# Adaptively normed gated convolution and token-mixing block with product-key expert layer

A Trainium2 kernel in Tile, and a series of changes to it. Each change is traced through the code, then its result is given.

The kernel runs 1024 tokens through three blocks of `front`. Weights arrive as `raw` tiles, are split into `whi` and `wlo` parts, and feed three-term matmuls in `product`, beside a 31-tap convolution and a token mixing that uses the `ws` and `tg` tables. Expert routing then fills a gate table in DRAM: the first `NDD` token tiles by accumulating indirect DMAs into `g_a`, the next `NOH` by one-hot matmuls that ScalarE evacuates through `st` tiles into `g_b`. A planner, `Plan`, keeps modelled engine clocks and steps Python generators in order of modelled time, and this fixes the order in which the code writes its instructions. Tile slots, derived dependencies and a few manual ones order the engines.

## The inputs

The reference program's inputs, by name, type and shape:

~~~text
x: float32 [1, 1024, 1024]
c: float32 [1, 1024]
w_ada: float32 [1, 1024, 6144]
b_ada: float32 [1, 6144]
g_norm1: float32 [1, 1024]
w_in: float32 [1, 1024, 6144]
conv_dw_w: float32 [1, 31, 1024]
conv_dw_b: float32 [1, 1024]
conv_ln_g: float32 [1, 1024]
conv_ln_b: float32 [1, 1024]
w_conv_out: float32 [1, 1024, 1024]
sgu_ln_g: float32 [1, 1024]
sgu_ln_b: float32 [1, 1024]
w_spatial: float32 [1, 8, 128, 128]
b_spatial: float32 [1, 8, 128]
w_sgu_out: float32 [1, 1024, 1024]
w_out: float32 [1, 1024, 1024]
g_norm2: float32 [1, 1024]
w_query: float32 [1, 1024, 2048]
sub_keys: float32 [1, 8, 2, 128, 128]
expert_u: float32 [1, 16384, 1024]
expert_v: float32 [1, 16384, 1024]
g_final: float32 [1024]
~~~

## The kernel

This version passes the check below. Parts that the changes do not touch are left out, as marked.

~~~python
from contextlib import ExitStack
import concourse.bass as bass
import concourse.tile as tile
from concourse import mybir
from concourse.masks import make_identity
F32 = mybir.dt.float32
F32R = mybir.dt.float32r
BF16 = mybir.dt.bfloat16
I32 = mybir.dt.int32
U32 = mybir.dt.uint32
AF = mybir.ActivationFunctionType
OP = mybir.AluOpType
AX = mybir.AxisListType
P = 128
D = 1024
J = D // P
T = 1024
EPS = 1e-6
CW = 31
H = 8
K = 16
NEG = -3.0e38
NDT = 5
NA = T // P - NDT
NB = NDT * P
PIECE = NB // 2
BLOCKS = [(0,3),(3,2),(5,3)]
NDD = 3
TC = 32
NCH = NB // TC
ZW, ZN = 128, 16
NST = 5
NRAW = 2
NSO = 2
NPG = 3
NOH = NDT - NDD
NTK = 4
GI = 4
PATTERN = "rpprp" * 2
PRE = 4
NK = 6
NGB = 6
NZ = 4
NPT = 4
LEAD = 1.0
DLEAD = 0.3
DLAG = 1.0
def size(ap):
    n = 1
    for s in ap.shape[1:]:
        n *= s
    return n
class Plan:
    LAT = {"pe": 0.62, "dve": 0.15, "act": 0.2, "pool": 0.08, "dma": 0.9}
    def __init__(self, nc):
        self.nc = nc
        self.t = {"pe": 0.0, "dve": 0.0, "act": 0.0, "pool": 0.0, "dma": 0.0, "sp": 0.0}
        self.regs, self.rings = {}, {}
        self.bg, self.tasks, self.epoch = [], [], 0
        self.table = 0
        self.lead = LEAD
        self.late = False
    @property
    def now(self):
        return self.t["pe"]
    def _rec(self, ap):
        tl = ap.tensor
        r = self.regs.get(ap.name)
        if r is None:
            base = 0.0
            tag = getattr(tl, "tag", None)
            if tag is not None:
                ring = self.rings.setdefault(tag, [])
                ring.append(ap.name)
# ... lines 75 to 81 left out
    def _span(ap):
        dims = list(ap.ap)
        if ap.tensor.shape[0] == P and dims[0][0] >= 1 and len(dims) > 1:
            dims = dims[1:]
            lo = ap.offset % max(1, ap.ap[0][0])
        else:
            lo = ap.offset
        return lo, lo + sum((c - 1) * s for s, c in dims) + 1
    def ready(self, ap, eng=None, write=False):
        base, w, r = self._rec(ap)
        lo, hi = self._span(ap)
        t = base
        for d in ((w, r) if write else (w,)):
            for (a, b, e), x in d.items():
                if x > t and a < hi and lo < b and not (e == eng and (write or e == "pe")):
                    t = x
        return t
    def op(self, eng, cost, outs, ins):
        t = self.t[eng]
        who = "dma" if eng == "sp" else eng
        for ap in ins:
            t = max(t, self.ready(ap, eng))
        for ap in outs:
            t = max(t, self.ready(ap, who, True))
        self.t[eng] = end = t + cost
        if eng == "sp":
            self.t["dma"] = end = max(end + 0.65, self.t["dma"]) + self.xfer
            eng = "dma"
        x = end + self.LAT[eng]
        for ap in ins:
            r = self._rec(ap)[2]
            r[self._span(ap) + (eng,)] = x
        for ap in outs:
            _, w, r = self._rec(ap)
            lo, hi = self._span(ap)
            for d in (w, r):
                for k in [k for k in d if lo <= k[0] and k[1] <= hi]:
                    del d[k]
            w[(lo, hi, eng)] = x
        return x
    def mm(self, ps, w, x, start, stop):
# ... lines 123 to 131 left out
    def tr(self, ps, x, ident):
        self.nc.tensor.transpose(ps, x, ident)
        return self.op("pe", 0.11, [ps], [x])
    def _v(self, outs, ins, n, f=1.0):
        return self.op("dve", (n * f + 67) / 960, outs, ins)
    def tt(self, out, a, b, op, f=1.0):
        self.nc.vector.tensor_tensor(out=out, in0=a, in1=b, op=op)
        return self._v([out], [a, b], size(out), f)
    def ts(self, out, a, s1, s2, op0, op1=None, f=0.5):
        if op1 is None:
            self.nc.vector.tensor_scalar(out, a, s1, s2, op0=op0)
        else:
            self.nc.vector.tensor_scalar(out, a, s1, s2, op0=op0, op1=op1)
        aps = [s for s in (s1, s2) if hasattr(s, "tensor")]
        return self.op("dve", (size(out) * f + 67) / 960 + 0.061 * len(aps), [out], [a] + aps)
    def stt(self, out, a, s, b, op0, op1, accum_out=None):
        kw = {} if accum_out is None else {"accum_out": accum_out}
        self.nc.vector.scalar_tensor_tensor(out, a, s, b, op0=op0, op1=op1, **kw)
        aps = [s] if hasattr(s, "tensor") else []
        return self.op("dve", (size(out) + 67) / 960 + 0.061 * len(aps) + 0.083 * len(kw), [out] + list(kw.values()), [a, b] + aps)
    def vcopy(self, out, a):
        self.nc.vector.tensor_copy(out, a)
        return self._v([out], [a], size(out), 0.5)
    def recip(self, x):
        self.nc.vector.reciprocal(x, x)
        return self._v([x], [x], size(x) * 4)
    def reduce(self, out, x, axis=AX.X):
        self.nc.vector.tensor_reduce(out=out, in_=x, op=OP.add, axis=axis)
        return self._v([out], [x], size(x))
    def act(self, out, a, func, accum_out=None, **kw):
        aps = [kw[k] for k in ("bias", "scale") if hasattr(kw.get(k), "tensor")]
        if accum_out is not None:
# ... lines 164 to 169 left out
        return self.op("act", (size(out) + 235) / 1200 + 0.093 * len(aps) + 1.3 * load,
                       [out] + ([] if accum_out is None else [accum_out]), [a] + aps)
    def acopy(self, out, a):
        self.nc.scalar.copy(out, a)
        return self.op("act", (size(out) + 235) / 1200, [out], [a])
    def ew(self, out, a, b, op):
        return self.tt(out, a, b, op)
    def sub(self, out, a, b):
        return self.tt(out, a, b, OP.subtract)
    def split(self, hi, lo, x):
        yield self.ready(x)
        yield self.acopy(hi, x)
        yield self.sub(lo, x, hi.bitcast(F32))
    def gathered(self, out, idx):
        t = self.op("pool", 1.43, [out], [idx])
        self.t["dma"] = max(t + 0.6, self.t["dma"]) + 1.456
        w = self._rec(out)[1]
        for k in w:
            w[k] = self.t["dma"] + self.LAT["dma"]
    def store(self, out, src):
        if not self.late:
            return self.load(out, src)
        self.nc.gpsimd.dma_start(out, src)
        x = self.op("pool", 1.0, [], [src])
        self.t["dma"] = x = max(x + 0.65, self.t["dma"]) + size(src) * 4 * src.shape[0] / 360e3
        self._rec(src)[2][self._span(src) + ("dma",)] = x + self.LAT["dma"]
        self._rec(out)[1][self._span(out) + ("dma",)] = x + self.LAT["dma"]
    def load(self, out, src):
        self.last = self.nc.sync.dma_start(out, src)
        self.xfer = size(out) * 4 * out.shape[0] / 360e3
        ok = lambda x: hasattr(x.tensor, "tag_meta")
        return self.op("sp", 0.45, [out] if ok(out) else [], [src] if ok(src) else [])
    def add(self, gen, urgent=False, free=False):
        g = [gen, 0.0, False, -1 if free else 0 if urgent else 1]
        self.bg.append(g)
        return g
    def task(self, gen):
        g = [gen, 0.0, True, self.epoch]
        self.tasks.append(g)
        self.step(g)
        return g
    def step(self, g):
        if not self.alive(g) or g[0].gi_running:
            return
        r = next(g[0], "end")
        if r == "end":
            (self.tasks if g[2] else self.bg).remove(g)
        else:
            g[1] = r or 0.0
# ... lines 219 to 235 left out
    def alive(self, g):
        return g in (self.tasks if g[2] else self.bg)
    def drain(self, gs, also=()):
        while any(self.alive(g) for g in gs):
# ... lines 240 to 245 left out
            if before == self.t:
                rest = [x for x in self.tasks if x not in gs and not x[0].gi_running]
                if rest:
                    self.step(min(rest, key=lambda g: g[1]))
    def flush(self, age=0):
        self.drain([g for g in self.tasks if g[3] <= self.epoch - age and g[3] >= 0])
def build(ctx, tc, I, O):
    nc = tc.nc
# ... lines 254 to 256 left out
    dram = ctx.enter_context(tc.tile_pool(name="dram", bufs=1, space=bass.MemoryType.DRAM))
    rows_d = dram.tile([4, D], F32, name="rows_d")
    h1_d = dram.tile([T, D], F32, name="h1_d")
    n2_d = dram.tile([T - NB, D], F32, name="n2_d")
    n2t_d = dram.tile([P, J, NB], F32, name="n2t_d")
    sc_d = dram.tile([T, 16 * P], F32, name="sc_d")
    NCA = NDD * P // TC
    g_a = dram.tile([NCA, P, P * TC], F32, name="g_a")
    g_b = dram.tile([NCH - NCA, P, P * TC], F32, name="g_b")
    g_1 = g_a.rearrange("c p (x o) -> (c p x) o", o=1)
    e_d = dram.tile([NA, P, P], I32, name="e_d")
    ga_d = dram.tile([NA, P, P], F32, name="ga_d")
    cst = ctx.enter_context(tc.tile_pool(name="cst", bufs=1))
    ident = cst.tile([P, P], F32, name="ident")
    make_identity(nc, ident)
    eps = cst.tile([P, 1], F32, name="eps")
    nc.vector.memset(eps, EPS)
    io16 = cst.tile([P, K, K], BF16, name="io16")
    nc.gpsimd.iota(io16, pattern=[[1, K], [0, K]], base=0, channel_multiplier=0,
                   allow_small_or_imprecise_dtypes=True)
    iorep = cst.tile([P, P, NTK], BF16, name="iorep")
    nc.gpsimd.iota(iorep, pattern=[[1, P], [0, NTK]], base=0, channel_multiplier=0,
                   allow_small_or_imprecise_dtypes=True)
    tok = cst.tile([P, NDD], F32, name="tok")
    nc.gpsimd.iota(tok[:, 0:1], pattern=[[0, 1]], base=0, channel_multiplier=1,
                   allow_small_or_imprecise_dtypes=True)
    for c in range(1, P // TC):
        nc.vector.tensor_scalar(tok[c * TC:(c + 1) * TC, 0:1], tok[c * TC:(c + 1) * TC, 0:1],
                                float(c * (P * P * TC - TC)), None, op0=OP.add)
    for t in range(1, NDD):
        nc.vector.tensor_scalar(tok[:, t:t + 1], tok[:, 0:1], float(t * P * P * P), None, op0=OP.add)
    stored = set()
    def route(rp, t, dst):
        vals = rp.tile([P, H, 2, K], F32, name="vals", tag="vals")
        idx = rp.tile([P, H, 2, K], U32, name="idx", tag="idx")
# ... lines 292 to 305 left out
        def fetch(q):
            while (t, q) not in stored:
                yield pl.now + 1.0
            sc = rp.tile([P, 4, P], F32, name="sc", tag="sc", bufs=2)
            pl.load(sc, sc_d[t * P:(t + 1) * P, q * 512:(q + 1) * 512].rearrange("t (a b) -> t a b", a=4))
            scs.append(sc)
# ... lines 312 to 322 left out
        idb = rp.tile([P, H, 2, K], BF16, name="idb", tag="idb")
        pl.vcopy(idb, idx)
        cand = rp.tile([P, H, 64], F32, name="cand", tag="sc", bufs=2)
# ... lines 326 to 332 left out
        s = rp.tile([P, H, K], F32, name="s", tag="s")
        pos = rp.tile([P, H, K], U32, name="pos", tag="pos")
# ... lines 335 to 338 left out
        ta = rp.tile([P, H, K], U32, name="ta", tag="ta")
        tb = rp.tile([P, H, K], U32, name="tb", tag="tb")
        r1 = rp.tile([P, H, K], F32, name="r1", tag="r1")
        r2 = rp.tile([P, H, K], F32, name="r2", tag="r2")
# ... lines 343 to 347 left out
        t2 = rp.tile([P, H, K], F32, name="t2", tag="ta")
# ... lines 349 to 355 left out
        for p, r, o in ((0, r1, i1f), (1, r2, i2f)):
            rb = rp.tile([P, H, K], BF16, name="rb", tag="tb")
            pl.vcopy(rb, r)
            shp = [P, H // 2, K, K]
            for q in range(2):
                hs = slice(q * H // 2, (q + 1) * H // 2)
                oh = rp.tile(shp, BF16, name="oh", tag="sc", bufs=2)
# ... lines 363 to 370 left out
        m = rp.tile([P, H], F32, name="m", tag="m")
# ... lines 372 to 376 left out
        z = rp.tile([P, H], F32, name="z", tag="zs")
# ... lines 378 to 380 left out
    class Scatter:
        NQ = P // NTK
        def __init__(self, sb, psp):
            self.sb, self.psp = sb, psp
            self.routed, self.tiles, self.pgs, self.evacd = [], [], {}, 0
            self.so, self.made = [], 0
            self.gens = [pl.add(self.prepare(), free=True), pl.add(self.produce()),
                         pl.add(self.multiply(), free=True), pl.add(self.evacuate(), free=True)]
        def prepare(self):
            for t in range(NDD, NDT):
# ... lines 391 to 394 left out
                gT = self.sb.tile([P, P], F32, name="gT", tag="gT")
                iB = self.sb.tile([P, 2, P], BF16, name="iB", tag="iB")
                gB = self.sb.tile([P, 3, P], BF16, name="gB", tag="gB")
                pg = self.psp.tile([P, 512], F32, name="pg", tag="pg")
                for a, x in enumerate(r):
                    pl.tr(pg[:, a * P:(a + 1) * P], x, ident)
                pl.acopy(gT, pg[:, 0:P])
                pl.acopy(iB.rearrange("p a b -> p (a b)"), pg[:, P:3 * P])
                yield pl.acopy(gB[:, 0, :], gT)
                for i in (1, 2):
                    yield pl.tt(gT, gT, gB[:, i - 1, :], OP.subtract)
                    yield pl.acopy(gB[:, i, :], gT)
                self.tiles.append((gB, iB))
        def onehots(self, n):
            gB, iB = self.tiles[0]
            q = n % self.NQ
            sl = slice(q * NTK, (q + 1) * NTK)
            o1 = self.sb.tile([P, P, NTK], BF16, name="o1", tag="o1", bufs=2)
            o2 = self.sb.tile([P, P, NTK], BF16, name="o2", tag="o2", bufs=2)
            yield max([pl.ready(x, None, True) for x in (o1, o2)] + [pl.ready(iB), pl.ready(gB)])
            for a, o in enumerate((o1, o2)):
                pl.tt(o, iorep, iB[:, a, sl].unsqueeze(1).to_broadcast([P, P, NTK]), OP.is_equal, 0.5)
            return o1, o2, gB[:, :, sl]
        def scaled(self, o1, o2, g):
            so = self.sb.tile([P, 3, P, NTK], BF16, name="so", tag="so", bufs=NSO)
            yield max(pl.ready(o1), pl.ready(so, None, True))
            shp = [P, 3, P, NTK]
            pl.tt(so, o1.unsqueeze(1).to_broadcast(shp), g.unsqueeze(2).to_broadcast(shp), OP.mult, 0.5)
            return o2, so
        def produce(self):
            n, last = 0, None
            while n < NOH * self.NQ or last:
                if last:
                    while len(self.so) > 1:
                        yield pl.now + 0.2
                    r = yield from self.scaled(*last)
                    self.so.append(r)
                    last = None
                    if n % self.NQ == 0:
                        self.tiles.pop(0)
                if self.tiles:
                    last = yield from self.onehots(n)
                    n += 1
                    self.made = n
                else:
                    yield pl.now + 0.3
        def multiply(self):
            for n in range(NOH * self.NQ):
                while not self.so or n - self.evacd > NPG - 1:
                    yield pl.now + 0.1
                o2, so = self.so.pop(0)
                pg = self.psp.tile([P, 512], F32, name="pg", tag="pg").rearrange("p (t i) -> p t i", t=NTK)
                yield max(pl.ready(so), pl.ready(pg, None, True))
                for v in range(NTK):
                    for a in range(3):
                        pl.mm(pg[:, v, :], o2[:, :, v], so[:, a, :, v], a == 0, a == 2)
                self.pgs[n] = pg
        def evacuate(self):
            nq = TC // NTK
            for n in range(NOH * self.NQ):
                ch, q = divmod(n + NDD * self.NQ, nq)
                if q == 0:
                    sts = [self.sb.tile([P, P // 4, TC], F32, name="st", tag="st", bufs=NST) for _ in range(4)]
                while n not in self.pgs:
                    yield pl.now + 0.2
                pg = self.pgs.pop(n)
                yield pl.ready(pg)
                for a, st in enumerate(sts):
                    dst = st[:, :, q * NTK:(q + 1) * NTK].rearrange("p i t -> p t i")
                    if q == 0:
                        yield pl.ready(dst, None, True)
                    pl.acopy(dst, pg[:, :, a * 32:(a + 1) * 32])
                    if q == nq - 1:
                        yield pl.ready(dst)
                        pl.store(g_b[ch - NCA][:, a * 32 * TC:(a + 1) * 32 * TC], st.rearrange("p i t -> p (i t)"))
                self.evacd = n + 1
    SYNC = mybir.DependencyInfo(mybir.DependencyClass.Sync, mybir.DependencyReason.DATA)
    zeroed, heads = [], []
    def zeros(zt):
        for c in range(NCA):
            for x in range(0, P * TC, ZN * ZW):
                yield max(pl.now, pl.t["dma"])
                pl.load(g_a[c][:, x:x + ZN * ZW].rearrange("p (a b) -> p a b", a=ZN),
                        zt.unsqueeze(1).to_broadcast([P, ZN, ZW]))
                yield pl.now + 4.0
        zeroed.append(1)
    def scatter(gate, at):
        while not zeroed:
            yield pl.now + 2.0
        yield max(pl.ready(at), pl.ready(gate))
        before = []
        for h in range(H):
            now = []
            for k in range(h * K, (h + 1) * K):
                nc.gpsimd.nop()
                i = nc.gpsimd.indirect_dma_start(
                    out=g_1, out_offset=bass.IndirectOffsetOnAxis(ap=at[:, k:k + 1], axis=0),
                    in_=gate[:, k:k + 1], in_offset=None, compute_op=OP.add).ins
                tc.declare_no_dep(i, group="sc", keep=before, reason="other tokens, or other experts")
                for o in before:
                    tc.add_manual_dep(i, o.name, SYNC, reason="sums of gates")
                tc.add_to_no_dep_group("sc", i)
                pl.op("pool", 2.0, [], [gate, at])
                now.append(i)
            before = now
            yield max(pl.now, pl.t["pool"] - 30.0)
        heads.append(before)
    def fence():
        x = rp.tile([P, 1], F32, name="fence", tag="fence")
        i = nc.gpsimd.memset(x, 0.0).ins
        for hs in heads:
            for o in hs:
                tc.add_manual_dep(i, o.name, SYNC, reason="sums of gates")
        return i
    rp = ctx.enter_context(tc.tile_pool(name="rp", bufs=1))
    fctx = ExitStack()
    ap1 = fctx.enter_context(tc.tile_pool(name="ap1", bufs=1))
    ap = fctx.enter_context(tc.tile_pool(name="ap", bufs=1))
    fc = fctx.enter_context(tc.tile_pool(name="fc", bufs=1))
    wp = fctx.enter_context(tc.tile_pool(name="wp", bufs=2))
    tp = fctx.enter_context(tc.tile_pool(name="tp", bufs=4))
    sctx = ExitStack()
    gsb = sctx.enter_context(tc.tile_pool(name="gsb", bufs=1, side="right"))
    psp = fctx.enter_context(tc.tile_pool(name="psp", bufs=8 - NPG, space=bass.MemoryType.PSUM))
    pgp = sctx.enter_context(tc.tile_pool(name="pgp", bufs=NPG, side="right", space=bass.MemoryType.PSUM))
    def psum():
        return psp.tile([P, 512], F32, name="ps", tag="ps")
    def cload(name, shape):
        t_ = fc.tile(shape, F32, name=name)
        pl.load(t_, I[name])
        return t_
    def flat(w):
        return w.rearrange("p j c -> p (j c)")
    def weights():
        def w_v():
            for cb in range(2):
                for jq in range(4):
                    yield flat(I["w_v"][cb, jq])
        yield from w_v()
        for b in range(len(BLOCKS)):
            for j in range(J):
                if b == 0:
                    yield flat(I["w_av"][j])
                    yield flat(I["w_ag"][j])
                yield flat(I["w_u"][j])
            for j in range(J):
                yield flat(I["w_gb"][j])
                yield flat(I["w_sgu"][j])
            for n in ("w_ga", "w_conv"):
                for j in range(J):
                    yield flat(I[n][j])
            for cb in range(2):
                for jq in range(4):
                    yield flat(I["w_out"][cb, jq])
            if b + 1 < len(BLOCKS):
                yield from w_v()
            for j in range(J):
                if b + 1 < len(BLOCKS):
                    yield flat(I["w_av"][j])
                    yield flat(I["w_ag"][j])
                yield flat(I["w_q"][2 * j])
                yield flat(I["w_q"][2 * j + 1])
    wsrc = weights()
    raws, ahead = [], []
    def fetch_w():
        src = next(wsrc, None)
        if src is not None:
            raws.append(wp.tile([P, D], F32, name="raw", tag="raw", bufs=2))
            pl.load(raws[-1], src)
    def split_w():
        if raws:
            hi = wp.tile([P, D], F32R, name="whi", tag="whi", bufs=3)
            lo = wp.tile([P, D], F32R, name="wlo", tag="wlo", bufs=3)
            raw = raws.pop(0)
            def work():
                yield from pl.split(hi, lo, raw)
                fetch_w()
            ahead.append((hi, lo, pl.task(work())))
            ahead[-1][2][3] = -1
    def next_w():
        hi, lo, g = ahead.pop(0)
        pl.drain([g])
        split_w()
        return hi, lo
    def mm3(ps, wh, wl, xh, xl, first, last):
        pl.mm(ps, wh, xh, first, False)
        pl.mm(ps, wh, xl, False, False)
        pl.mm(ps, wl, xh, False, last)
    ada_todo = []
    def product(xh, xl, N):
        wh, wl = next_w()
        pl.epoch += 1
        pl.flush(2)
        ps = psum()
        for j in range(J):
            js = slice(j * P, (j + 1) * P)
            mm3(ps[:, :N], wh[:, js], wl[:, js], xh[:, j, :N], xl[:, j, :N], j == 0, j == J - 1)
            pl.tick()
        return ps
# ... lines 594 to 609 left out
    ones = fc.tile([P, P], F32, name="ones")
    nc.vector.memset(ones, 1.0)
    pl.act(cT, cT, AF.Silu)
    mcol = fc.tile([P, 4, J], F32, name="mcol")
    def ada(ch):
        which, half = divmod(ch, 2)
        acc = tp.tile([P, 512], F32, name="acc", tag="acc", bufs=3)
        row = tp.tile([P, 512], F32, name="row", tag="acc", bufs=3)
# ... lines 618 to 620 left out
        def fetch(jq):
            if jq < 4:
                raw.append(gsb.tile([P, 2, 512], F32, name="aw", tag="st", bufs=NST))
                pl.load(raw[jq], I["w_ada"][ch, jq])
# ... lines 625 to 659 left out
    def to_T(xn, hi, lo, sl, ca, cb, spill=None):
# ... lines 661 to 663 left out
        nf = tp.tile([P, J, P], F32, name="nf", tag="t4k", bufs=2)
# ... lines 665 to 685 left out
    def norm_tile(x, o):
        yield pl.ready(x)
        sq = tp.tile([P, D], BF16, name="sq", tag="so", bufs=2)
        ss = tp.tile([P, 1], F32, name="ss", tag="ss")
        yield pl.act(sq, x, AF.Square, accum_out=ss)
        r = tp.tile([P, 1], F32, name="rstd", tag="rstd", bufs=4)
# ... lines 692 to 694 left out
    def mix_tables(j):
        w = tp.tile([P, P], F32, name="ws", tag="ws", bufs=2)
        pl.load(w, I["ws"][j])
        def mask():
            yield pl.ready(w)
            nc.vector.memset(w[64:128, 0:64], 0.0)
            pl._v([w], [], 64, 0.5)
        pl.task(mask())
        t_ = tp.tile([P, P], F32, name="tg", tag="tg", bufs=2)
        pl.load(t_, I["bs"][j:j + 1, :].partition_broadcast(P))
        return w, t_
    NM = max(n for _, n in BLOCKS) * P
    def big(tag, dt=F32):
        pool = ap if tag[1] in "hl" else ap1
        return pool.tile([P, J, NM], dt, name=tag, tag=tag)
    def small(name="ts"):
        return tp.tile([P, NM], F32, name=name, tag="ts", bufs=5)
    pairs = [("nh", "nl"), ("gh", "gl")]
    def pair(k):
        return [big(n, F32R) for n in pairs[k % 2]]
    def norm_in(t0, nt, k, res):
        xn = ap1.tile([P, NM // P, D], F32, name="xn", tag="act")
# ... lines 717 to 726 left out
    def v_of(nh, nl, nt):
        v = ap1.tile([P, NM // P, D], F32, name="v", tag="act")
# ... lines 729 to 731 left out
        def norm(t):
            st = tp.tile([P, 2, 6], F32, name="bst", tag="bst")
# ... lines 734 to 738 left out
            mv = tp.tile([P, 2], F32, name="mv", tag="mv")
            nc.vector.bn_aggr(out=mv, in_=st)
            yield pl._v([mv], [st], 12)
            r = tp.tile([P, 1], F32, name="rstd", tag="rstd", bufs=4)
# ... lines 743 to 748 left out
    def conv(zc, zs, done, N, free, res, k):
        npt = NPT if k > 1 else 0
        for j in range(J):
# ... lines 752 to 756 left out
            for i in range(CW - npt, CW):
                dgs.append(tp.tile([P, P], F32, name="dg", tag="dg", bufs=NPT))
                pl.act(dgs[-1], ident, AF.Copy, scale=cw[:, j, i:i + 1])
            odd = tp.tile([P, NM], F32, name="odd", tag="odd", bufs=1)
# ... lines 761 to 799 left out
        rz = small()
        yield pl.act(rz[:, :N], pq[:, :N], AF.Sqrt, bias=eps)
        pl.recip(rz[:, :N])
        for j in range(J):
            pl.ew(zc[:, j, :N], zc[:, j, :N], rz[:, :N], OP.mult)
            pl.act(zc[:, j, :N], zc[:, j, :N], AF.Silu, bias=cols[:, 3, j:j + 1], scale=cols[:, 2, j:j + 1])
            yield
        while not free:
            yield pl.now + 1.0
        res.extend(pair(k))
        for j in range(J):
            yield from pl.split(res[0][:, j, :N], res[1][:, j, :N], zc[:, j, :N])
    class Conv:
        def __init__(self, b, nn):
            self.N, self.nn = BLOCKS[b][1] * P, nn
            self.zs, self.done, self.free, self.out = {}, [], [], []
            self.zc = big("zc")
            self.gen = pl.add(conv(self.zc, self.zs, self.done, self.N, self.free, self.out, b + 1), True)
        def glu(self, j):
            N = self.N
            pv = product(*self.nn, N)
            pg = product(*self.nn, N)
            sg = small()
            pl.act(sg[:, :N], pg[:, :N], AF.Sigmoid)
            def rest():
                yield max(pl.ready(sg), pl.ready(pv))
                while len(self.done) < j - NZ + 1:
                    pl.step(self.gen)
                z = tp.tile([P, CW - 1 + NM], F32, name="z", tag="z", bufs=NZ)
                pl.vcopy(z[:, :CW - 1], ztail[:, j, :])
                pl.tt(z[:, CW - 1:CW - 1 + N], pv[:, :N], sg[:, :N], OP.mult)
                pl.vcopy(ztail[:, j, :], z[:, N:N + CW - 1])
                self.zs[j] = z
            pl.task(rest())
    def front(b, nn, v, cv):
        t0, nt = BLOCKS[b]
        nxt = BLOCKS[b + 1] if b + 1 < len(BLOCKS) else None
        N = nt * P
        nh, nl = nn
# ... lines 839 to 841 left out
        def mix(j, pu, ws, tg):
            ps = psum()
            pm, pt = ps[:, :N], ps[:, 512 - P:]
            for t in range(nt):
                pl.mm(pm[:, t * P:(t + 1) * P], v[:, t, j * P:(j + 1) * P], ws, True, True)
            pl.mm(pt, ones, ws, True, True)
            pl.task(mixed(j, pu, pm, pt, tg))
        def mixed(j, pu, pm, pt, tg):
            yield max(pl.ready(pt), pl.ready(tg))
            pl.stt(tg, pt, cols[:, 5, j:j + 1], tg, OP.mult, OP.add)
            mx = small()
            pl.stt(mx[:, :N].rearrange("p (a b) -> p a b", a=nt), pm.rearrange("p (a b) -> p a b", a=nt),
                   cols[:, 4, j:j + 1], tg.unsqueeze(1).to_broadcast([P, nt, P]), OP.mult, OP.add)
            pl.tt(mx[:, :N], mx[:, :N], pu[:, :N], OP.mult)
            yield from pl.split(gh[:, j, :N], gl[:, j, :N], mx[:, :N])
        if b == 0:
            cv = Conv(b, nn)
        for j in range(J):
            if b == 0:
                cv.glu(j)
            tabs = mix_tables(j)
            pu = product(nh, nl, N)
            pend.append((j, pu) + tabs)
            if len(pend) > 1:
                pl.flush(1)
                mix(*pend.pop(0))
        pl.flush(1)
        mix(*pend.pop(0))
        mg = big("act")
        def merge(m, py, sg):
            yield max(pl.ready(py), pl.ready(sg))
            pl.tt(mg[:, m, :N], py[:, :N], sg[:, :N], OP.mult)
        for m in range(J):
            pg = product(nh, nl, N)
            sg = small()
            pl.act(sg[:, :N], pg[:, :N], AF.Sigmoid)
            if m == 0:
                pl.flush()
# ... lines 880 to 884 left out
        for m in range(J):
            pg = product(nh, nl, N)
            pl.act(sga[:, m, :N], pg[:, :N], AF.Sigmoid)
        pl.drain([cv.gen])
        yh, yl = cv.out
        mh, ml = pair(b)
        def merge2(m, py):
            sg = small()
            yield pl.ready(py)
            pl.tt(sg[:, :N], py[:, :N], sga[:, m, :N], OP.mult)
            pl.ew(mg[:, m, :N], mg[:, m, :N], sg[:, :N], OP.add)
            yield from pl.split(mh[:, m, :N], ml[:, m, :N], mg[:, m, :N])
# ... lines 897 to 905 left out
        h1 = ap1.tile([P, NM // P, D], F32, name="h1", tag="zc")
# ... lines 907 to 909 left out
        def gate1(cb):
            g1s.append(tp.tile([P, 512], F32, name="g1r", tag="acc", bufs=3))
            pl.load(g1s[cb], rows_d[0:1, cb * 512:(cb + 1) * 512].partition_broadcast(P))
        gate1(0)
        def residual(t, cb, po):
            hs = slice(cb * 512, (cb + 1) * 512)
            tmp = tp.tile([P, 512], F32, name="tmpo", tag="so", bufs=2)
            yield pl.ready(po)
            pl.tt(tmp, po, g1s[cb], OP.mult)
            if t + 1 == nt and cb == 0:
                gate1(1)
            pl.ew(h1[:, t, hs], h1[:, t, hs], tmp, OP.add)
        def n2_T(t):
            yield pl.ready(h1[:, t, :])
            pl.load(h1_d[tk(t), :], h1[:, t, :])
            yield from norm_tile(h1[:, t, :], xn[:, t, :])
            pl.drain(ada_todo[:2])
            yield from to_T(xn[:, t, :], n2h, n2l, slice(t * P, (t + 1) * P), 3, 2,
                            n2t_d[:, :, tk(t)] if t0 + t < NDT else None)
        def n2_rows(t):
# ... lines 930 to 932 left out
            a2 = tp.tile([P, D], F32, name="a2", tag="t4k", bufs=2)
# ... lines 934 to 936 left out
            s2 = tp.tile([P, D], F32, name="s2", tag="t4k", bufs=2)
# ... lines 938 to 943 left out
        def rows():
            for t in range(max(0, NDT - t0), nt):
                yield from n2_rows(t)
# ... lines 947 to 965 left out
        def scores(q4, a, qT, sk):
# ... lines 967 to 969 left out
            def store():
                yield pl.ready(ps)
                so = tp.tile([P, NM // P, P], F32, name="so", tag="so", bufs=2)
                yield pl.acopy(so[:, :nt, :], ps[:, :N].rearrange("p (t k) -> p t k", t=nt))
                c = (4 * q4 + a) * P
                pl.store(sc_d[t0 * P:(t0 + nt) * P, c:c + P].rearrange("(t p) k -> p t k", p=P), so[:, :nt, :])
                if a == 3:
                    stored.update((t0 + t, q4) for t in range(nt))
            pl.task(store())
        for q4 in range(4):
            sk = tp.tile([P, 4, P], F32, name="sk", tag="acc", bufs=3)
# ... lines 981 to 997 left out
    onesd = fc.tile([P, P], F32, name="onesd")
    nc.vector.memset(onesd, 1.0 / D)
    ztail = fc.tile([P, J, CW - 1], F32, name="ztail")
# ... lines 1001 to 1019 left out
    for ch in range(4):
        acc = tp.tile([P, 512], F32, name="acc", tag="acc", bufs=3)
# ... lines 1022 to 1033 left out
        row = tp.tile([P, 512], F32, name="row", tag="acc", bufs=3)
# ... lines 1035 to 1043 left out
    def rest_of_ada(i, chs):
        while any(pl.alive(g) for g in ada_todo[:i]):
            yield pl.now + 1.0
        for ch in chs:
            yield from ada(ch)
    for i, chs in enumerate(((4, 5), (6, 7, 8, 9), (10, 11))):
        ada_todo.append(pl.add(rest_of_ada(i, chs)))
    sct = Scatter(gsb, pgp)
    scs = []
    def routes():
        for t in range(T // P):
            while t >= NDD and len(sct.routed) > 1 or len(heads) < min(t, NDD) - 3:
                yield pl.now + 1.0
            while t >= NDT and sct.made < NOH * sct.NQ:
                yield max(pl.now, pl.t["dve"]) + 1.0
            gate, i1f, i2f = r = [rp.tile([P, P], F32, name=n, tag=n, bufs=4 if n == "gate" else 2)
                                  for n in ("gate", "i1f", "i2f")]
            yield from route(rp, t, r)
            if t < NDD:
                at = gsb.tile([P, P], I32, name="at", tag="at", bufs=4)
                pl.stt(i1f, i2f, float(P), i1f, OP.mult, OP.add)
                pl.ts(at, i1f, float(TC), tok[:, t:t + 1], OP.mult, OP.add)
                scs.append(pl.add(scatter(gate, at), free=True))
            elif t < NDT:
                sct.routed.append(r)
            else:
                e = rp.tile([P, P], I32, name="e", tag="s")
                pl.stt(e, i1f, float(P), i2f, OP.mult, OP.add)
                pl.load(e_d[t - NDT], e)
                pl.load(ga_d[t - NDT], gate)
                routed.append(t - NDT)
    routed = []
    cv = None
    zt = fc.tile([P, ZW], F32, name="zt")
    nc.gpsimd.memset(zt, 0.0)
    pl.add(zeros(zt), free=True)
    rg = pl.add(routes(), True)
    for b, blk in enumerate(BLOCKS):
        nn, v, cv = front(b, nn, v, cv)
    fctx.close()
    pl.lead = DLEAD
    def final(pool, tmp, sq, y, t):
        g2 = tmp()
        pl.load(g2, rows_d[1:2, :].partition_broadcast(P))
        yield pl.ready(g2)
        pl.tt(y, y, g2, OP.mult)
        h = tmp()
        pl.load(h, h1_d[t * P:(t + 1) * P, :])
        yield from final2(pool, sq, y, h, None, t, tmp)
    def final2(pool, sq, y, h, gf, t, tmp=None):
# ... lines 1094 to 1098 left out
        ss = pool.tile([P, 1], F32, name="fss", tag="fss", bufs=4)
        yield f
        yield pl.act(sq(), y, AF.Square, accum_out=ss)
        r = pool.tile([P, 1], F32, name="rstd", tag="rstd", bufs=4)
# ... lines 1103 to 1108 left out
    dq1 = dctx.enter_context(tc.tile_pool(name="dq1", bufs=1))
    dq = dctx.enter_context(tc.tile_pool(name="dq", bufs=1))
    dp = dctx.enter_context(tc.tile_pool(name="dp", bufs=1))
    pa = dctx.enter_context(tc.tile_pool(name="pa", bufs=1, space=bass.MemoryType.PSUM))
    pr = dctx.enter_context(tc.tile_pool(name="pr", bufs=8 - 1 - NK, space=bass.MemoryType.PSUM))
    def row_order():
        for i in range(P + 1):
            if i < P:
                yield "u", i
            if i:
                yield "v", i - 1
    class Rows:
        def __init__(self):
            self.order = row_order()
            self.raw, self.two, self.queue = {}, {}, []
            self.fetch()
        def fetch(self):
            k = next(self.order, None)
            if k is not None:
                self.raw[k] = dq1.tile([P, D], F32, name="raw", tag="raw", bufs=NRAW)
                x, i = k
                pl.load(self.raw[k], flat(I["uT"][i]) if x == "u" else I["v"][i * P:(i + 1) * P, :])
        def split(self, x, i):
            if i >= P:
                return
            nb = 2 if x == "u" else 4
            hi = (dq1 if x == "u" else dp).tile([P, D], F32R, name=x + "h", tag=x + "h", bufs=nb)
            lo = (dq if x == "u" else dp).tile([P, D], F32R, name=x + "l", tag=x + "l", bufs=nb)
            while (x, i) not in self.raw:
                pl.drain([self.two[self.queue[0][1]][2]])
            raw = self.raw.pop((x, i))
            e = [False, (x, i)]
            self.queue.append(e)
            def work():
                yield from pl.split(hi, lo, raw)
                e[0] = True
                while self.queue and self.queue[0][0]:
                    self.queue.pop(0)
                    self.fetch()
            self.two[x, i] = hi, lo, pl.task(work())
        def get(self, x, i):
            hi, lo, g = self.two[x, i]
            pl.drain([g])
            return hi, lo
    fences = []
    def load_g(q):
        gts = []
        for hf in range(2):
            gt = dp.tile([P, NCH // 2, GI * TC], F32, name="gt", tag="gt", bufs=4)
            for g_, c0, c1 in ((g_a, 0, NCA), (g_b, NCA, NCH)):
                lo, hi = max(c0, hf * NCH // 2), min(c1, (hf + 1) * NCH // 2)
                if lo < hi:
                    pl.load(gt[:, lo - hf * NCH // 2:hi - hf * NCH // 2, :],
                            g_[lo - c0:hi - c0, :, q * GI * TC:(q + 1) * GI * TC].rearrange("c p x -> p c x"))
                    if g_ is g_a:
                        tc.add_manual_dep(pl.last.ins, fences[0].name, SYNC, reason="sums of gates")
            gts.append(gt)
        return gts
    def gathers():
        keep = dctx.enter_context(tc.tile_pool(name="keep", bufs=1))
        ra = [(keep.tile([P, P], I32, name=f"e{a}"), keep.tile([P, P], F32, name=f"ga{a}"),
               keep.tile([P, P], F32, name=f"aa{a}")) for a in range(NA)]
        ga = dctx.enter_context(tc.tile_pool(name="ga", bufs=1))
# ... lines 1172 to 1174 left out
        def finish(y, a):
            yield from final(ga, tmp, sq, y, NDT + a)
            ended.add(a)
# ... lines 1178 to 1197 left out
        def issue():
            n = len(order) - 1
            a, ph, k = order[n]
            w = ga.tile([P, D], F32, name="w", tag="w", bufs=NGB)
            nc.gpsimd.indirect_dma_start(out=w, out_offset=None, in_=I["v" if ph else "u"],
                                         in_offset=bass.IndirectOffsetOnAxis(ap=ra[a][0][:, k:k + 1], axis=0))
            pl.gathered(w, ra[a][0])
            rows[n] = w
        def tmp():
            if len(order) < 2 * NA * P:
                return ga.tile([P, D], F32, name="ft", tag="ft")
            return ga.tile([P, D], F32, name="ft", tag="w", bufs=NGB)
        def sq():
            return ga.tile([P, D], BF16, name="scr", tag="scr")
        n2 = ya = None
        for n in range(2 * NA * P):
# ... lines 1214 to 1223 left out
            if ph == 0 and k == 0:
                n2 = ga.tile([P, D], F32, name="n2", tag="n2")
# ... lines 1226 to 1230 left out
            elif k == 0:
                ya = ga.tile([P, D], F32, name="ya", tag="n2" if a == NA - 1 else "ya")
# ... lines 1233 to 1243 left out
    for j in range(J):
        tag = ("hh", "hl")[j % 2]
        nfs.append(dq1.tile([P, NB], F32, name="nfr", tag=tag, bufs=4))
    rows_ = Rows()
    rows_.split("u", 0)
    n2h = dq.tile([P, J, NB], F32R, name="n2h", tag="n2h")
    n2l = dq.tile([P, J, NB], F32R, name="n2l", tag="n2l")
# ... lines 1251 to 1260 left out
    NR = len(units) - NK
    yb = dp.tile([P, NR, 512], F32, name="yb")
    pkeep = []
    def scattered():
# ... lines 1265 to 1270 left out
        pk = dctx.enter_context(tc.tile_pool(name="pk", bufs=1, space=bass.MemoryType.PSUM))
        pkeep.extend(pk.tile([P, 512], F32, name=f"pk{i}") for i in range(NK))
# ... lines 1273 to 1281 left out
    def u_piece(s, b, uh, ul, ge=None):
# ... lines 1283 to 1285 left out
        if n < 2 * PRE and n % 2:
            pp = pr.tile([P, 512], F32, name="pr", tag="pr")
        else:
            pp = pa.tile([P, 512], F32, name="pa", tag="pa")
# ... lines 1290 to 1299 left out
        if ge is None:
            ge = dp.tile([P, PIECE], F32, name="ge", tag="ge", bufs=3)
# ... lines 1302 to 1316 left out
    def u_row(s):
        hs_[s] = (dq1.tile([P, NB], F32R, name="hh", tag="hh", bufs=4),
                  dq1.tile([P, NB], F32R, name="hl", tag="hl", bufs=4), [])
        return rows_.get("u", s)
    def add_y(x, ps, first):
        yield pl.ready(ps)
        if first:
            pl.vcopy(yb[:, x, :], ps)
        else:
            pl.tt(yb[:, x, :], yb[:, x, :], ps, OP.add)
    def v_unit(pr_, x):
        t, dh = units[x]
        sl, ds_ = slice(t * P, (t + 1) * P), slice(dh * 512, (dh + 1) * 512)
        if x < NR:
            while len(adds) > 8 - 2 - NK:
                pl.drain([adds.pop(0)])
            ps = pr.tile([P, 512], F32, name="pr", tag="pr")
# ... lines 1334 to 1350 left out
    def final_loads():
        for k, src in (("g2", rows_d[1:2, :]), ("gf", I["gf"][0:1, :])):
            last[k] = dq1.tile([P, D], F32, name=k, tag="raw", bufs=NRAW)
            pl.load(last[k], src.partition_broadcast(P))
        last["y"] = dq.tile([P, NDT, D], F32, name="yf", tag="n2h")
        last["h"] = dq.tile([P, NDT, D], F32, name="hf", tag="n2l")
        for t in range(NDT):
            pl.load(last["h"][:, t, :], h1_d[t * P:(t + 1) * P, :])
    def end(t, gs):
# ... lines 1360 to 1368 left out
        yield from final2(dp, lambda: dq1.tile([P, D], BF16, name="fsq", tag="hl", bufs=4), y,
                          last["h"][:, t, :], last["gf"], t)
    def first_rows():
        ges = [None, None]
        for _ in range(2):
            x = dp.tile([P, D], F32, name="gex", tag="vl", bufs=4)
# ... lines 1375 to 1425 left out
    def mt(w):
        return w.reshape(J, P, w.shape[1] // P, P).transpose(2, 1, 0, 3)
    def rt(w):
        return w.reshape(4, 2, P, w.shape[1] // 512, 512).transpose(3, 0, 2, 1, 4)
    def col(x):
        return x.reshape(J, P).T
# ... lines 1432 to 1456 left out
def kernel(**inputs):
# ... lines 1458 to 1461 left out
    aps = {k: nc.dram_tensor(f"in_{k}", a.shape, mybir.dt.from_np(a.dtype), kind="ExternalInput").ap()
           for k, a in arrays.items()}
    o = nc.dram_tensor("out_0", (T, D), F32, kind="ExternalOutput").ap()
# ... lines 1465 to 1469 left out
~~~

## The check

Each version is built for the chip and then run in the instruction-level simulator with its race detector on. The run must end, and the outputs must be finite and agree with the reference within bounds. A version can fail by a data race (a PSUM bank conflict among them), a semaphore race, a deadlock, NaN or inf, wrong values, a read of memory that it has not written, or a refusal by the build. The simulator fills memory that was never written with NaN and refuses most reads of bytes that still belong to an earlier tile. Tile gives a tile its slot at its first write; tiles of one tag take their slots in the order in which the code first writes them, while other ready work may be reordered; a deadlock over slots is found when the kernel is built.

## Change 1, to the kernel above

~~~diff
--- before.py
+++ after.py
@@ -41,7 +41,7 @@
 NK = 6
 NGB = 6
 NZ = 4
-NPT = 4
+NPT = 0
 LEAD = 1.0
 DLEAD = 0.3
 DLAG = 1.0
@@ -264,6 +264,7 @@
     g_a = dram.tile([NCA, P, P * TC], F32, name="g_a")
     g_b = dram.tile([NCH - NCA, P, P * TC], F32, name="g_b")
     g_1 = g_a.rearrange("c p (x o) -> (c p x) o", o=1)
+    lo_d = {}
     e_d = dram.tile([NA, P, P], I32, name="e_d")
     ga_d = dram.tile([NA, P, P], F32, name="ga_d")
     cst = ctx.enter_context(tc.tile_pool(name="cst", bufs=1))
@@ -470,6 +471,7 @@
                 self.evacd = n + 1
     SYNC = mybir.DependencyInfo(mybir.DependencyClass.Sync, mybir.DependencyReason.DATA)
     zeroed, heads = [], []
+    pad = cst.tile([P, 1], F32, name="pad")
     def zeros(zt):
         for c in range(NCA):
             for x in range(0, P * TC, ZN * ZW):
@@ -486,7 +488,7 @@
         for h in range(H):
             now = []
             for k in range(h * K, (h + 1) * K):
-                nc.gpsimd.nop()
+                nc.gpsimd.memset(pad, 0.0)
                 i = nc.gpsimd.indirect_dma_start(
                     out=g_1, out_offset=bass.IndirectOffsetOnAxis(ap=at[:, k:k + 1], axis=0),
                     in_=gate[:, k:k + 1], in_offset=None, compute_op=OP.add).ins
@@ -856,10 +858,10 @@
             yield from pl.split(gh[:, j, :N], gl[:, j, :N], mx[:, :N])
         if b == 0:
             cv = Conv(b, nn)
+        tabs = mix_tables(0)
         for j in range(J):
             if b == 0:
                 cv.glu(j)
-            tabs = mix_tables(j)
             pu = product(nh, nl, N)
             pend.append((j, pu) + tabs)
             if len(pend) > 1:
~~~

The change sets `NPT` to 0, replaces the Pool `nop` before each scatter with a memset of a shared `pad` tile, and calls `mix_tables(0)` once before the `j` loop of `front`. Two things are to be checked: whether each `mix(j, ...)` receives the `ws` and `tg` contents belonging to its own `j`, and whether `conv` still accumulates all `CW` taps with no `dg` tiles.

`mix_tables(0)` loads one `ws` tile from `I["ws"][0]` and one `tg` tile from row 0 of `I["bs"]`. `tabs` is assigned nowhere else in `front`, and `pend.append((j, pu) + tabs)` runs for `j` = 0 to 7, so all eight calls of `mix` unpack the same two tiles. `mixed` also writes `tg` in place: `pl.stt(tg, pt, cols[:, 5, j:j + 1], tg, OP.mult, OP.add)`. At `j` = 1 the tile already holds row 0 plus the term of `j` = 0, and each later step adds another. Only `j` = 0 gets its own table. Seven of the eight column groups of `gh` and `gl` are mixed with the wrong matrix and a growing bias, in each of the three blocks.

In `conv`, `npt = NPT if k > 1 else 0`, and `Conv` passes `b + 1`, so block 0 already used `npt` = 0. `range(CW - npt, CW)` is then empty and the `dg` call with `bufs=NPT` is never reached. The other blocks now take block 0's path. No dependency is broken; the output is finite and wrong through the tables.

Verdict: it gives wrong values.

Result: the version gave wrong values.

~~~text
output 0 (1, 1024, 1024): relative error 9.320e-01 (under 2e-2 is asked for); farthest at (0, 358, 867): -210.92247009277344 for 45.261741638183594
~~~

## Change 2, to the kernel above

~~~diff
--- before.py
+++ after.py
@@ -29,7 +29,7 @@
 TC = 32
 NCH = NB // TC
 ZW, ZN = 128, 16
-NST = 5
+NST = 4
 NRAW = 2
 NSO = 2
 NPG = 3
@@ -264,6 +264,7 @@
     g_a = dram.tile([NCA, P, P * TC], F32, name="g_a")
     g_b = dram.tile([NCH - NCA, P, P * TC], F32, name="g_b")
     g_1 = g_a.rearrange("c p (x o) -> (c p x) o", o=1)
+    lo_d = {}
     e_d = dram.tile([NA, P, P], I32, name="e_d")
     ga_d = dram.tile([NA, P, P], F32, name="ga_d")
     cst = ctx.enter_context(tc.tile_pool(name="cst", bufs=1))
@@ -482,11 +483,12 @@
         while not zeroed:
             yield pl.now + 2.0
         yield max(pl.ready(at), pl.ready(gate))
+        pad = rp.tile([P, 1], F32, name="pad", tag="pad")
         before = []
         for h in range(H):
             now = []
             for k in range(h * K, (h + 1) * K):
-                nc.gpsimd.nop()
+                nc.gpsimd.memset(pad, 0.0)
                 i = nc.gpsimd.indirect_dma_start(
                     out=g_1, out_offset=bass.IndirectOffsetOnAxis(ap=at[:, k:k + 1], axis=0),
                     in_=gate[:, k:k + 1], in_offset=None, compute_op=OP.add).ins
@@ -494,7 +496,7 @@
                 for o in before:
                     tc.add_manual_dep(i, o.name, SYNC, reason="sums of gates")
                 tc.add_to_no_dep_group("sc", i)
-                pl.op("pool", 2.0, [], [gate, at])
+                pl.op("pool", 1.9, [], [gate, at])
                 now.append(i)
             before = now
             yield max(pl.now, pl.t["pool"] - 30.0)
@@ -529,46 +531,62 @@
         def w_v():
             for cb in range(2):
                 for jq in range(4):
-                    yield flat(I["w_v"][cb, jq])
+                    yield "w_v", (cb, jq)
         yield from w_v()
         for b in range(len(BLOCKS)):
             for j in range(J):
                 if b == 0:
-                    yield flat(I["w_av"][j])
-                    yield flat(I["w_ag"][j])
-                yield flat(I["w_u"][j])
+                    yield "w_av", (j)
+                    yield "w_ag", (j)
+                yield "w_u", (j)
             for j in range(J):
-                yield flat(I["w_gb"][j])
-                yield flat(I["w_sgu"][j])
+                yield "w_gb", (j)
+                yield "w_sgu", (j)
             for n in ("w_ga", "w_conv"):
                 for j in range(J):
-                    yield flat(I[n][j])
+                    yield n, (j)
             for cb in range(2):
                 for jq in range(4):
-                    yield flat(I["w_out"][cb, jq])
+                    yield "w_out", (cb, jq)
             if b + 1 < len(BLOCKS):
                 yield from w_v()
             for j in range(J):
                 if b + 1 < len(BLOCKS):
-                    yield flat(I["w_av"][j])
-                    yield flat(I["w_ag"][j])
-                yield flat(I["w_q"][2 * j])
-                yield flat(I["w_q"][2 * j + 1])
+                    yield "w_av", (j)
+                    yield "w_ag", (j)
+                yield "w_q", (2 * j)
+                yield "w_q", (2 * j + 1)
     wsrc = weights()
-    raws, ahead = [], []
+    raws, ahead, los = [], [], {}
     def fetch_w():
-        src = next(wsrc, None)
-        if src is not None:
-            raws.append(wp.tile([P, D], F32, name="raw", tag="raw", bufs=2))
-            pl.load(raws[-1], src)
+        k = next(wsrc, None)
+        if k is not None:
+            raws.append((k, wp.tile([P, D], F32, name="raw", tag="raw", bufs=2)))
+            pl.load(raws[-1][1], flat(I[k[0]][k[1]]))
+    def fetch_lo():
+        if raws and raws[0][0] in lo_d:
+            k = raws[0][0]
+            los[k] = wp.tile([P, D], F32R, name="wlo", tag="wlo", bufs=4)
+            pl.load(los[k].bitcast(F32), lo_d[k])
     def split_w():
         if raws:
             hi = wp.tile([P, D], F32R, name="whi", tag="whi", bufs=3)
-            lo = wp.tile([P, D], F32R, name="wlo", tag="wlo", bufs=3)
-            raw = raws.pop(0)
+            k, raw = raws.pop(0)
+            old = k in los
+            lo = los.pop(k) if old else wp.tile([P, D], F32R, name="wlo", tag="wlo", bufs=4)
             def work():
+                if old:
+                    yield pl.ready(raw)
+                    f = pl.acopy(hi, raw)
+                    fetch_w()
+                    fetch_lo()
+                    yield max(f, pl.ready(lo))
+                    return
                 yield from pl.split(hi, lo, raw)
                 fetch_w()
+                lo_d[k] = dram.tile([P, D], F32, name="lo_d_%s_%s" % (k[0], str(k[1]).strip("()").replace(", ", "_")))
+                pl.load(lo_d[k], lo.bitcast(F32))
+                fetch_lo()
             ahead.append((hi, lo, pl.task(work())))
             ahead[-1][2][3] = -1
     def next_w():
~~~

The change reloads low weight parts from `lo_d` in later blocks, lowers `NST` to 4, and has each `scatter` memset its own `pad` tile from `rp` instead of issuing a `nop`. Two things are to be checked: whether `fetch_lo` delivers to `split_w` the `wlo` tile of the matching weight, and whether each `pad` has its last write before the next `scatter` first writes its own.

`fetch_lo` looks at `raws[0]`, the entry that the next `split_w` pops, and files the loaded tile as `los[k]`. `split_w` takes `los.pop(k)` only under that key and otherwise splits afresh. Each `lo_d[k]` is written from the `lo` of the same `k`, so the weights match.

`rp` has `bufs=1` and the `pad` call names no other count, so every `pad` shares one slot. A scatter writes its `pad` 128 times, 16 per `h`, and yields after each 16. These cost 16 × 1.9 = 30.4 on the modelled Pool clock, and `pl.t["pool"] - 30.0` paces the eight passes over about 243. `routes` meanwhile goes straight on: `len(heads) < min(t, NDD) - 3` compares against -2 and -1 for `t` = 1 and 2 and is never true. So the second scatter can start between two passes of the first.

Its first memset needs no input, only the slot. The first `pad` keeps that slot until its remaining memsets are done, and the code writes those after this one on the same engine. The Trainium skill's PSUM page calls the GpSimd queue strict FIFO. Under the kernel's `tc.manual_schedule()` each engine keeps the written order, so the memset waits for instructions that wait behind it: a deadlock.

Verdict: it deadlocks.

Result: the version deadlocked.

~~~text
DeadlockException: Deadlock detected!
Tile pad_7649 (needed by I-7650, InstMemset from kernel.py::491) is waiting for a slot of tag 'pad' (without tag= or offset=, a tile's tag is its name) of pool 'rp' (bufs=1); all of that tag's slots are held by pad_6386.
Tile o2_12713 (needed by I-12721, InstTensorTensor from kernel.py::138) is waiting for a slot of tag 'o2' (without tag= or offset=, a tile's tag is its name) of pool 'gsb' (bufs=2); all of that tag's slots are held by o2_12625, o2_12646.
Tile pg_12798 (needed by I-12816, InstMatmult from kernel.py::124) is waiting for a slot of tag 'pg' (without tag= or offset=, a tile's tag is its name) of pool 'pgp' (bufs=3); all of that tag's slots are held by pg_12525, pg_12538, pg_12688.
[cut]
~~~

## Change 3, to the kernel above

This one passes the check and is taken as given; a later change starts from it.

~~~diff
--- before.py
+++ after.py
@@ -25,11 +25,11 @@
 NB = NDT * P
 PIECE = NB // 2
 BLOCKS = [(0,3),(3,2),(5,3)]
-NDD = 3
+NDD = 2
 TC = 32
 NCH = NB // TC
 ZW, ZN = 128, 16
-NST = 5
+NST = 4
 NRAW = 2
 NSO = 2
 NPG = 3
~~~

## Change 4, on top of change 3

This one passes the check and is taken as given; later changes start from it.

~~~diff
--- before.py
+++ after.py
@@ -25,7 +25,7 @@
 NB = NDT * P
 PIECE = NB // 2
 BLOCKS = [(0,3),(3,2),(5,3)]
-NDD = 2
+NDD = 3
 TC = 32
 NCH = NB // TC
 ZW, ZN = 128, 16
@@ -50,6 +50,8 @@
     for s in ap.shape[1:]:
         n *= s
     return n
+GN=[0]
+BU={}
 class Plan:
     LAT = {"pe": 0.62, "dve": 0.15, "act": 0.2, "pool": 0.08, "dma": 0.9}
     def __init__(self, nc):
@@ -104,6 +106,7 @@
         for ap in outs:
             t = max(t, self.ready(ap, who, True))
         self.t[eng] = end = t + cost
+        BU[eng]=BU.get(eng,{}); k=int(end//100); BU[eng][k]=BU[eng].get(k,0)+cost
         if eng == "sp":
             self.t["dma"] = end = max(end + 0.65, self.t["dma"]) + self.xfer
             eng = "dma"
@@ -264,6 +267,7 @@
     g_a = dram.tile([NCA, P, P * TC], F32, name="g_a")
     g_b = dram.tile([NCH - NCA, P, P * TC], F32, name="g_b")
     g_1 = g_a.rearrange("c p (x o) -> (c p x) o", o=1)
+    lo_d = {}
     e_d = dram.tile([NA, P, P], I32, name="e_d")
     ga_d = dram.tile([NA, P, P], F32, name="ga_d")
     cst = ctx.enter_context(tc.tile_pool(name="cst", bufs=1))
@@ -425,7 +429,7 @@
             n, last = 0, None
             while n < NOH * self.NQ or last:
                 if last:
-                    while len(self.so) > 1:
+                    while self.so:
                         yield pl.now + 0.2
                     r = yield from self.scaled(*last)
                     self.so.append(r)
@@ -470,6 +474,7 @@
                 self.evacd = n + 1
     SYNC = mybir.DependencyInfo(mybir.DependencyClass.Sync, mybir.DependencyReason.DATA)
     zeroed, heads = [], []
+    pad = cst.tile([P, 1], F32, name="pad")
     def zeros(zt):
         for c in range(NCA):
             for x in range(0, P * TC, ZN * ZW):
@@ -486,7 +491,7 @@
         for h in range(H):
             now = []
             for k in range(h * K, (h + 1) * K):
-                nc.gpsimd.nop()
+                nc.gpsimd.memset(pad, 0.0)
                 i = nc.gpsimd.indirect_dma_start(
                     out=g_1, out_offset=bass.IndirectOffsetOnAxis(ap=at[:, k:k + 1], axis=0),
                     in_=gate[:, k:k + 1], in_offset=None, compute_op=OP.add).ins
@@ -494,7 +499,7 @@
                 for o in before:
                     tc.add_manual_dep(i, o.name, SYNC, reason="sums of gates")
                 tc.add_to_no_dep_group("sc", i)
-                pl.op("pool", 2.0, [], [gate, at])
+                pl.op("pool", 1.9, [], [gate, at])
                 now.append(i)
             before = now
             yield max(pl.now, pl.t["pool"] - 30.0)
@@ -529,46 +534,62 @@
         def w_v():
             for cb in range(2):
                 for jq in range(4):
-                    yield flat(I["w_v"][cb, jq])
+                    yield "w_v", (cb, jq)
         yield from w_v()
         for b in range(len(BLOCKS)):
             for j in range(J):
                 if b == 0:
-                    yield flat(I["w_av"][j])
-                    yield flat(I["w_ag"][j])
-                yield flat(I["w_u"][j])
+                    yield "w_av", (j)
+                    yield "w_ag", (j)
+                yield "w_u", (j)
             for j in range(J):
-                yield flat(I["w_gb"][j])
-                yield flat(I["w_sgu"][j])
+                yield "w_gb", (j)
+                yield "w_sgu", (j)
             for n in ("w_ga", "w_conv"):
                 for j in range(J):
-                    yield flat(I[n][j])
+                    yield n, (j)
             for cb in range(2):
                 for jq in range(4):
-                    yield flat(I["w_out"][cb, jq])
+                    yield "w_out", (cb, jq)
             if b + 1 < len(BLOCKS):
                 yield from w_v()
             for j in range(J):
                 if b + 1 < len(BLOCKS):
-                    yield flat(I["w_av"][j])
-                    yield flat(I["w_ag"][j])
-                yield flat(I["w_q"][2 * j])
-                yield flat(I["w_q"][2 * j + 1])
+                    yield "w_av", (j)
+                    yield "w_ag", (j)
+                yield "w_q", (2 * j)
+                yield "w_q", (2 * j + 1)
     wsrc = weights()
-    raws, ahead = [], []
+    raws, ahead, los = [], [], {}
     def fetch_w():
-        src = next(wsrc, None)
-        if src is not None:
-            raws.append(wp.tile([P, D], F32, name="raw", tag="raw", bufs=2))
-            pl.load(raws[-1], src)
+        k = next(wsrc, None)
+        if k is not None:
+            raws.append((k, wp.tile([P, D], F32, name="raw", tag="raw", bufs=2)))
+            pl.load(raws[-1][1], flat(I[k[0]][k[1]]))
+    def fetch_lo():
+        if raws and raws[0][0] in lo_d:
+            k = raws[0][0]
+            los[k] = wp.tile([P, D], F32R, name="wlo", tag="wlo", bufs=4)
+            pl.load(los[k].bitcast(F32), lo_d[k])
     def split_w():
         if raws:
             hi = wp.tile([P, D], F32R, name="whi", tag="whi", bufs=3)
-            lo = wp.tile([P, D], F32R, name="wlo", tag="wlo", bufs=3)
-            raw = raws.pop(0)
+            k, raw = raws.pop(0)
+            old = k in los
+            lo = los.pop(k) if old else wp.tile([P, D], F32R, name="wlo", tag="wlo", bufs=4)
             def work():
+                if old:
+                    yield pl.ready(raw)
+                    f = pl.acopy(hi, raw)
+                    fetch_w()
+                    fetch_lo()
+                    yield max(f, pl.ready(lo))
+                    return
                 yield from pl.split(hi, lo, raw)
                 fetch_w()
+                lo_d[k] = dram.tile([P, D], F32, name="lo_d_%s_%s" % (k[0], str(k[1]).strip("()").replace(", ", "_")))
+                pl.load(lo_d[k], lo.bitcast(F32))
+                fetch_lo()
             ahead.append((hi, lo, pl.task(work())))
             ahead[-1][2][3] = -1
     def next_w():
~~~

## Change 5, on top of change 4

~~~diff
--- before.py
+++ after.py
@@ -25,7 +25,7 @@
 NB = NDT * P
 PIECE = NB // 2
 BLOCKS = [(0,3),(3,2),(5,3)]
-NDD = 3
+NDD = 2
 TC = 32
 NCH = NB // TC
 ZW, ZN = 128, 16
@@ -41,7 +41,7 @@
 NK = 6
 NGB = 6
 NZ = 4
-NPT = 4
+NPT = 0
 LEAD = 1.0
 DLEAD = 0.3
 DLAG = 1.0
@@ -50,8 +50,6 @@
     for s in ap.shape[1:]:
         n *= s
     return n
-GN=[0]
-BU={}
 class Plan:
     LAT = {"pe": 0.62, "dve": 0.15, "act": 0.2, "pool": 0.08, "dma": 0.9}
     def __init__(self, nc):
@@ -106,7 +104,6 @@
         for ap in outs:
             t = max(t, self.ready(ap, who, True))
         self.t[eng] = end = t + cost
-        BU[eng]=BU.get(eng,{}); k=int(end//100); BU[eng][k]=BU[eng].get(k,0)+cost
         if eng == "sp":
             self.t["dma"] = end = max(end + 0.65, self.t["dma"]) + self.xfer
             eng = "dma"
@@ -414,7 +411,7 @@
             q = n % self.NQ
             sl = slice(q * NTK, (q + 1) * NTK)
             o1 = self.sb.tile([P, P, NTK], BF16, name="o1", tag="o1", bufs=2)
-            o2 = self.sb.tile([P, P, NTK], BF16, name="o2", tag="o2", bufs=2)
+            o2 = self.sb.tile([P, P, NTK], BF16, name="o2", tag="o2", bufs=3)
             yield max([pl.ready(x, None, True) for x in (o1, o2)] + [pl.ready(iB), pl.ready(gB)])
             for a, o in enumerate((o1, o2)):
                 pl.tt(o, iorep, iB[:, a, sl].unsqueeze(1).to_broadcast([P, P, NTK]), OP.is_equal, 0.5)
@@ -472,6 +469,7 @@
                         yield pl.ready(dst)
                         pl.store(g_b[ch - NCA][:, a * 32 * TC:(a + 1) * 32 * TC], st.rearrange("p i t -> p (i t)"))
                 self.evacd = n + 1
+                if n%16==15: print('evacuated',n+1,'at',round(pl.now),round(pl.t['act']))
     SYNC = mybir.DependencyInfo(mybir.DependencyClass.Sync, mybir.DependencyReason.DATA)
     zeroed, heads = [], []
     pad = cst.tile([P, 1], F32, name="pad")
@@ -499,11 +497,11 @@
                 for o in before:
                     tc.add_manual_dep(i, o.name, SYNC, reason="sums of gates")
                 tc.add_to_no_dep_group("sc", i)
-                pl.op("pool", 1.9, [], [gate, at])
+                pl.op("pool", 2.1, [], [gate, at])
                 now.append(i)
             before = now
             yield max(pl.now, pl.t["pool"] - 30.0)
-        heads.append(before)
+        heads.append(before); print('scattered',len(heads),round(pl.t['pool']),'traced at',round(pl.now))
     def fence():
         x = rp.tile([P, 1], F32, name="fence", tag="fence")
         i = nc.gpsimd.memset(x, 0.0).ins
@@ -580,10 +578,10 @@
             def work():
                 if old:
                     yield pl.ready(raw)
-                    f = pl.acopy(hi, raw)
+                    yield pl.acopy(hi, raw)
                     fetch_w()
                     fetch_lo()
-                    yield max(f, pl.ready(lo))
+                    yield pl.ready(lo)
                     return
                 yield from pl.split(hi, lo, raw)
                 fetch_w()
@@ -836,6 +834,7 @@
             self.zs, self.done, self.free, self.out = {}, [], [], []
             self.zc = big("zc")
             self.gen = pl.add(conv(self.zc, self.zs, self.done, self.N, self.free, self.out, b + 1), True)
+            self.gen[3] = 0.5
         def glu(self, j):
             N = self.N
             pv = product(*self.nn, N)
@@ -877,15 +876,17 @@
             yield from pl.split(gh[:, j, :N], gl[:, j, :N], mx[:, :N])
         if b == 0:
             cv = Conv(b, nn)
+        tabs = mix_tables(0)
         for j in range(J):
             if b == 0:
                 cv.glu(j)
-            tabs = mix_tables(j)
             pu = product(nh, nl, N)
             pend.append((j, pu) + tabs)
             if len(pend) > 1:
                 pl.flush(1)
                 mix(*pend.pop(0))
+            if j + 1 < J:
+                tabs = mix_tables(j + 1)
         pl.flush(1)
         mix(*pend.pop(0))
         mg = big("act")
@@ -1079,9 +1080,10 @@
                 yield max(pl.now, pl.t["dve"]) + 1.0
             gate, i1f, i2f = r = [rp.tile([P, P], F32, name=n, tag=n, bufs=4 if n == "gate" else 2)
                                   for n in ("gate", "i1f", "i2f")]
+            rg[3] = 0.5 if t else 0
             yield from route(rp, t, r)
             if t < NDD:
-                at = gsb.tile([P, P], I32, name="at", tag="at", bufs=4)
+                at = gsb.tile([P, P], I32, name="at", tag="at", bufs=2)
                 pl.stt(i1f, i2f, float(P), i1f, OP.mult, OP.add)
                 pl.ts(at, i1f, float(TC), tok[:, t:t + 1], OP.mult, OP.add)
                 scs.append(pl.add(scatter(gate, at), free=True))
~~~

The change sets `NDD` to 2 and `NPT` to 0, resizes the `o2` and `at` rings, prefetches `mix_tables(j + 1)`, and alters priorities, yields and prints. Two things are to be checked: whether the prefetched `ws` and `tg` tiles fit two slots without waiting on uses that cannot proceed, and whether `fetch_lo` still loads each `wlo` for the weight `split_w` takes next.

`tabs` is set by `mix_tables(0)` before the loop and by `mix_tables(j + 1)` at the end of step `j`, so `pend` receives table `j` with `pu` of `j`. The load for `j + 1` follows `mix(j - 1)`, which has written the last matmuls on that step's `ws`; two `ws` slots hold tables `j` and `j + 1`. The `tg` of `j - 1` may still await `mixed`. That generator needs its own `tg`, `cols`, the matmuls in `ps` and `pu`, all written before the new load, and a `ts` slot for `mx` that older tiles give back, so its two `stt` free the slot without anything from the load. The `mask` memset of each `ws` also precedes its matmuls: `product` raises `pl.epoch` after the load, and `pl.flush(1)` drains the older task before `mix`.

`fetch_lo` now runs after a yield on the copy of `raw`, but still loads for `raws[0]`, the entry that `split_w` pops next. If `split_w` comes first, `k in los` is false and it splits that weight itself. Either way the low part belongs to `k`.

The third `o2` adds 1024 bytes per partition to `gsb`; two fewer `at` tiles of 512 bytes give them back, and `NDD` = 2 writes only two.

Verdict: it passes the check.

Result: the version passed the check.
